# A change to a kernel

A Trainium2 kernel in raw Bass. Each change is traced through the code before it is run; then its result is given, and at the end why.

## The inputs

From the reference program:

~~~python
D_MODEL = 1024
BATCH = 1
SEQ = 128
DEPTH = 2
DEC_BATCH = 1
DEC_SEQ = 512
PAST_LEN = 128
GRID_W = 64
H_A = 6
DA = 32
V_A = 2 * DA
W_B = 256
CONV_W = 3
H_C = 6
NOPE_C = 64
ROPE_C = 32
QK_C = NOPE_C + ROPE_C
V_C = 64
Q_RANK = 192
KV_RANK = 128
IN_COLS = 2 * H_A * 2 * DA + H_A * V_A + 3 * W_B + Q_RANK + KV_RANK + ROPE_C
MIX_W = H_A * V_A + W_B + H_C * V_C
D_FF = 2816
N_EXPERTS = 8
TOP_K = 2
MOE_FF = 1024
N_DENSE = (DEPTH + 1) // 2
N_MOE = DEPTH // 2
ROPE_THETA = 10000.0
Q_BLOCK = 128
EPS = 1e-6
F32 = jnp.float32
kernel_name = 'hybrid_diffattn_shortconv_mla_denoise_step'
~~~

The reference program's inputs, by name, type and shape:

~~~text
x_prompt: float32 [1, 128, 1024]
x_sample: float32 [1, 512, 1024]
cache_diff_k: float32 [1, 2, 128, 6, 2, 32]
cache_diff_v: float32 [1, 2, 128, 6, 64]
cache_mla_ckv: float32 [1, 2, 128, 128]
cache_mla_krope: float32 [1, 2, 128, 32]
c: float32 [1, 1024]
c_ctx: float32 [1024]
w_ada: float32 [2, 1024, 6144]
b_ada: float32 [2, 6144]
norm_mix: float32 [2, 1024]
norm_ffn: float32 [2, 1024]
w_in: float32 [2, 1024, 2272]
qnorm_a: float32 [2, 32]
knorm_a: float32 [2, 32]
lambda_q1: float32 [2, 32]
lambda_k1: float32 [2, 32]
lambda_q2: float32 [2, 32]
lambda_k2: float32 [2, 32]
subln_a: float32 [2, 64]
conv_w: float32 [2, 3, 256]
conv_b: float32 [2, 256]
norm_qa: float32 [2, 192]
w_qb: float32 [2, 192, 576]
norm_kva: float32 [2, 128]
w_kb: float32 [2, 128, 384]
w_vb: float32 [2, 128, 384]
qnorm_c: float32 [2, 96]
knorm_c: float32 [2, 96]
w_out: float32 [2, 1024, 1024]
ffn_w_gate: float32 [1, 1024, 2816]
ffn_w_up: float32 [1, 1024, 2816]
ffn_w_down: float32 [1, 2816, 1024]
router_w: float32 [1, 1024, 8]
moe_w_gate: float32 [1, 8, 1024, 1024]
moe_w_up: float32 [1, 8, 1024, 1024]
moe_w_down: float32 [1, 8, 1024, 1024]
~~~

## The kernel

This version passes the check below. Parts that the changes do not touch are left out, as marked.

~~~python
import math
from contextlib import ExitStack
import numpy as np
import concourse.bass as bass
from concourse import mybir
P = 128
D_MODEL, KC = 1024, 8
CTX, LAT = 128, 512
TOK = CTX + LAT
NT = TOK // P
HALF = TOK // 2
DEPTH = 2
HEADS = 6
DA, VA_W = 32, 64
NOPE, ROPE_W = 64, 32
QK = NOPE + ROPE_W
Q_RANK, KV_RANK = 192, 128
QR = Q_RANK // 2
A_W = HEADS * 2 * DA
W_B = 256
C_W = Q_RANK + KV_RANK + ROPE_W
IN_COLS = 3 * A_W + 3 * W_B + C_W
B_COL = 3 * A_W
C_COL = B_COL + 3 * W_B
D_FF, EXPERTS, MOE_FF = 2816, 8, 1024
GRID_W = 64
EPS = 1e-6
KEYS = 5 * P
KT_TILES = 6
RAW_SLOTS = 4
UNIT = 2048
ADA_COLS = UNIT // KC
ADA_UNITS = 6 * D_MODEL // ADA_COLS
N_ADA = DEPTH * ADA_UNITS
U_CONV, U_QKV, U_LATENT, U_OUT, U_FFN = 0, 3, 11, 12, 16
ROUND = 12
DENSE_ROUNDS = 2
TAIL_FF = D_FF - DENSE_ROUNDS * MOE_FF
TAIL_PAIRS = TAIL_FF // 256
FFN_UNITS = [DENSE_ROUNDS * ROUND + 2 * TAIL_PAIRS + 4, EXPERTS * ROUND]
LAYER_U = [N_ADA, N_ADA + U_FFN + FFN_UNITS[0]]
SMALL_W = HEADS * QK * 2 + 2 * A_W
R_MIX, R_FFN, R_BADA, R_CW, R_CB, R_QA, N_ROWS = 0, 8, 16, 64, 70, 72, 74
G_QA, G_KA, G_SUB, G_KV, G_QC, G_KC, G_W = 0, 32, 64, 128, 256, 352, 448
M_SHIFT1, M_SCALE1, M_GATE1, M_SHIFT2, M_SCALE2, M_GATE2 = 0, 8, 16, 24, 32, 40
NORMS = 31
ITEMS = 2 * HEADS * NT
A_ITEMS = HEADS * NT
SCORES = 3 * HEADS * NT
TURNS = 9 * HEADS
TILE_ORDER = [1, 2, 3, 4, 0]
def products_before(u, parity=None):
    n = 0
    for v in range(N_ADA, u):
        r = v - LAYER_U[v >= LAYER_U[1]]
        if (r < U_QKV or r >= U_OUT) and (parity is None or v % 2 == parity):
            n += 1
    return n
def score_of(j, c):
    return 2 * j + c if j < A_ITEMS else A_ITEMS + j
def comps_of(j):
    return 2 if j < A_ITEMS else 1
def groups_of(h):
    return 6 if h < HEADS else 3
def groups_before(h):
    return 6 * min(h, HEADS) + 3 * max(h - HEADS, 0)
def groups_at(k, place):
    if k < 0 or k % NT > 2 or k // NT + 1 >= 2 * HEADS:
        return None
    h = k // NT + 1
    if groups_of(h) == 6:
        return h, 2 * (k % NT) + place
    return (h, k % NT) if place == 0 else None
class Chain:
    def __init__(self, engine, sem):
        self.engine, self.sem, self.n, self.offset = engine, sem, 0, 0
    def then(self, instruction):
        self.n += 1
        instruction.then_inc(self.sem, 1)
        self.engine.wait_ge(self.sem, self.n + self.offset)
    def begin(self, offset):
        self.start, self.offset = self.n, offset
        return self.n
    def end(self, start, per, trips):
        assert self.n - start == per, (self.n - start, per)
        self.n, self.offset = start + per * trips, 0
def trunk_program(nc, I, O):
    f32, f32r = mybir.dt.float32, mybir.dt.float32r
    ALU, ACT, AX = mybir.AluOpType, mybir.ActivationFunctionType, mybir.AxisListType
    nc_base = (nc.sbuf_base + 31) // 32 * 32
    ctx = ExitStack()
    with ctx:
        def at(name, shape, offset, dt=f32):
            return nc.alloc_sbuf_tensor_at(name, shape, dt, offset=nc_base + offset)
        OFF_X, OFF_RAW, OFF_SPLIT, OFF_H = 0, 20480, 53248, 86016
        OFF_R = OFF_H + 40960
        OFF_QC, OFF_E, OFF_OB = OFF_R + 35328, OFF_R + 46848, OFF_R + 62208
        OFF_U = OFF_R + 67328
        OFF_CN = OFF_U + 3200
        OFF_S = OFF_R + 77568
        xT = at("xT", [P, KC, TOK], OFF_X)
        raw = [at(f"raw{i}", [P, UNIT], OFF_RAW + i * UNIT * 4) for i in range(RAW_SLOTS)]
        split = [at(f"split{i}", [P, 2, UNIT], OFF_SPLIT + i * UNIT * 8, f32r) for i in range(2)]
        H = at("H", [P, 2, KC, TOK], OFF_H, f32r)
        MIX = at("MIX", [P, 2, KC, TOK], OFF_H, f32r)
        VC = at("VC", [P, KT_TILES, A_W], OFF_H)
        PT = [at(f"PT{i}", [P, KEYS], OFF_H + 9216 + 2560 * i) for i in range(2)]
        KCn = at("KCn", [P, KT_TILES, HEADS, QK], OFF_H + 18432)
        OFF_CT = OFF_H + 32256
        CQT = [at(f"CQT{i}", [QR, 2, 2, P], OFF_CT + 3072 * i, f32r) for i in range(2)]
        CKT = [at(f"CKT{i}", [P, 2, P], OFF_CT + 3072 * i + 2048, f32r) for i in range(2)]
        rope_c = at("rope_c", [P, HEADS, ROPE_W], OFF_CT + 6144)
        QA = at("QA", [P, NT, A_W], OFF_R)
        KA = at("KA", [P, KT_TILES, A_W], OFF_R + 7680)
        VA = at("VA", [P, KT_TILES, A_W], OFF_R + 16896)
        rope_a = at("rope_a", [P, A_W], OFF_R + 26112)
        QC = at("QC", [P, NT, HEADS, QK], OFF_QC)
        OC = at("OC", [P, NT, HEADS * QK], OFF_QC)[:, :, 0:A_W]
        WL = at("WL", [P, 2, SMALL_W], OFF_E, f32r)
        E = at("E", [P, 3, 2, KEYS], OFF_E)
        CONV = at("CONV", [P, 2, TOK], OFF_OB)
        UU = at("UU", [P, 2, TOK], OFF_U)
        rstdT = at("rstdT", [P, TOK], OFF_U)
        sqn = at("sqn", [P, HEADS * QK], OFF_U)
        CC = at("CC", [P, KV_RANK + ROPE_W], OFF_U + 2560)
        HM = at("HM", [P, 2, TOK], OFF_U + 5120)
        CN = at("CN", [P, NT, C_W], OFF_CN)
        KS = at("KS", [P, KT_TILES, 2, 4, DA], OFF_U)
        QT = [at(f"QT{s}", [P, 2, TOK], OFF_SPLIT + s * 16384, f32r) for s in range(2)]
        KT = [at(f"KT{s}", [P, 2, KT_TILES * P], OFF_SPLIT + s * 16384 + 5120, f32r) for s in range(2)]
        QS = [at(f"QS{s}", [P, NT, 2, 4, DA], OFF_SPLIT + s * 16384 + 11264) for s in range(2)]
        LT = [at(f"LT{s}", [QK, (NT + KT_TILES) * P], OFF_SPLIT + s * 16384) for s in range(2)]
        ACTB = at("ACTB", [P, 2, KC, TOK], OFF_R, f32r)
        COMB = at("COMB", [P, EXPERTS, TOK], OFF_R + 40960)
        SG = at("SG", [P, 2, TOK], OFF_R + 61440)
        AT = at("AT", [P, 2, TOK], OFF_R + 66560)
        RW = at("RW", [P, KC * EXPERTS], OFF_R + 71680)
        RWS = at("RWS", [P, 2, KC * EXPERTS], OFF_R + 71936, f32r)
        LG = at("LG", [P, NT, EXPERTS], OFF_R + 72448)
        TOP = at("TOP", [P, NT, 8], OFF_R + 72608)
        IDX = at("IDX", [P, NT, 8], OFF_R + 72768, mybir.dt.uint32)
        IDXF = at("IDXF", [P, NT, 8], OFF_R + 72928)
        GT = at("GT", [P, NT, 4], OFF_R + 73088)
        CB = at("CB", [P, 2, NT, EXPERTS], OFF_R + 73184)
        xn = at("xn", [P, NT, D_MODEL], OFF_H)
        VR = at("VR", [P, DEPTH, P], OFF_R)
        CR = at("CR", [2 * KC, P], OFF_R + 1024)
        LB = at("LB", [P, DEPTH, 4, DA], OFF_R + 1536)
        s_off = [OFF_S]
        def small(name, width, dt=f32):
            t = at(name, [P, width], s_off[0], dt)
            s_off[0] += -(-width * 4 // 32) * 32
            return t
        ident, ones = small("ident", P), small("ones", P)
        MOD = small("MOD", DEPTH * 48 * 2)[:, :].rearrange("p (l m v) -> p l m v", l=DEPTH, v=2)
        GS = small("GS", DEPTH * 2 * KC * 2)[:, :].rearrange("p (l n k v) -> p l n k v", l=DEPTH, n=2, v=2)
        VEC = small("VEC", DEPTH * N_ROWS)[:, :].rearrange("p (l r) -> p l r", l=DEPTH)
        ROPE = small("ROPE", 4 * 64)[:, :].rearrange("p (t s d) -> p t s d", t=4, s=2)
        GR = small("GR", DEPTH * G_W)[:, :].rearrange("p (l g) -> p l g", l=DEPTH)
        CSIL = small("CSIL", 2 * KC)[:, :].rearrange("p (v k) -> p k v", v=2)
        CSPLIT = small("CSPLIT", 4 * KC, f32r)[:, :].rearrange("p (k v) -> p k v", k=KC)
        LAM, LTMP = small("LAM", DEPTH), small("LTMP", DEPTH * 2)
        SS, SSC = small("SS", 24), small("SSC", 4)
        RT, RTC = small("RT", 24), small("RTC", 4)
        NT_ = small("NT_", 24)
        NM, SM, RC, CNEG = small("NM", 6), small("SM", 6), small("RC", 6), small("CNEG", 3)
        iota8, eps = small("iota8", 8), small("eps", 1)
        assert nc_base + s_off[0] <= nc.sbuf_usable_end, (nc_base + s_off[0], nc.sbuf_usable_end)
        PS = ctx.enter_context(nc.psum_tensor("PS", [P, 8, 512], f32))
        PSF = PS[:, :, :].rearrange("p b n -> p (b n)")
        names = ("const_ready small_loaded x_loaded x_turned x_stored vec_turned vec_stored silu_c "
                 "silu_hi silu_lo ada_hi ada_out mod_ready lam_in lam_summed lam_exp setup_done "
                 "split_hi split_lo unit_used sq_ready sq_used hm_ready h_hi h_lo "
                 "setA_free setB_free proj_ready proj_free "
                 "nsq_ready nsq_used root_ready x_root eps_ready normed roped cache_loaded stores "
                 "ct_turned ct_hi ct_lo lat_ready lat_q lat_k subln_gained "
                 "stacked turned turn_out scored max_ready exp_ready w_ready pt_ready pt_out o_ready o_stored "
                 "subln_done mix_turned mix_hi mix_lo conv_hi conv_lo act_ready act_hi act_lo "
                 "router_loaded router_hi router_lo logits_ready top_ready top_exp comb_ready comb_turned comb_stored "
                 "y_turned y_storedA y_storedB dve act pool iota_ready").split()
        S = {n: ctx.enter_context(nc.semaphore(n)) for n in names}
        raw_ready = [ctx.enter_context(nc.semaphore(f"raw_ready{i}")) for i in range(RAW_SLOTS)]
        set_free = [S["setA_free"], S["setB_free"]]
        block = ctx.enter_context(nc.Block())
        def raw_count(n):
            extra = sum(32 for l in range(DEPTH)
                        if LAYER_U[l] + U_LATENT <= n
                        and (LAYER_U[l] + U_LATENT - n) % RAW_SLOTS == 0)
            return 16 * (n // RAW_SLOTS + 1) + extra
        def layer_rounds(l):
            return (DENSE_ROUNDS, TAIL_PAIRS) if l == 0 else (EXPERTS, 0)
        V_RANGES = [(0, 0, CTX), (1, CTX, TOK)]
        HALVES = [[(0, 0, CTX), (1, CTX, HALF)], [(1, 0, HALF)]]
        root_at = [l * NORMS + m + 1 for l in range(DEPTH) for m in range(NORMS) if not 2 * NT <= m < 3 * NT]
        def sets(u, r, parity):
            n = products_before(u, parity)
            return n if r is None else r * (ROUND // 2) + n
        @block.sync
        def _(sp):
            def free_slot(n, value=None):
                if n < RAW_SLOTS:
                    return
                sp.wait_ge(S["split_lo"], n - RAW_SLOTS + 1 + (0 if value is None else value))
            def load(n, source, kc, cols, value=None):
                free_slot(n, value)
                dst = raw[n % RAW_SLOTS][:, 0:kc * cols].rearrange("p (k c) -> p k c", k=kc)
                sp.dma_start(dst, source).then_inc(raw_ready[n % RAW_SLOTS], 16)
            def chunks(w):
                return w.rearrange("(k p) n -> p k n", p=P)
# ... lines 210 to 217 left out
                for row, name, n in ((R_MIX, "norm_mix", 8), (R_FFN, "norm_ffn", 8), (R_BADA, "b_ada", 48),
                                     (R_CB, "conv_b", 2)):
                    sp.dma_start(VR[row:row + n, l, :], I[name][l].rearrange("(k p) -> k p", p=P)).then_inc(
                        S["small_loaded"], 16)
                sp.dma_start(VR[R_CW:R_CW + 6, l, :], I["conv_w"][l].rearrange("w (k p) -> (w k) p", p=P)).then_inc(
                    S["small_loaded"], 16)
                sp.dma_start(VR[R_QA:R_QA + 2, l, 0:QR], I["norm_qa"][l].rearrange("(k p) -> k p", p=QR)).then_inc(
                    S["small_loaded"], 16)
            N_COLUMN_LOADS = 2 + 6 * DEPTH
            for l in range(DEPTH):
                w = chunks(I["w_ada"][l])
                for j in range(ADA_UNITS):
                    n = l * ADA_UNITS + j
                    load(n, w[:, :, j * ADA_COLS:(j + 1) * ADA_COLS], KC, ADA_COLS)
            for l in range(DEPTH):
                base = LAYER_U[l]
                w = chunks(I["w_in"][l])
                for j, col in enumerate((B_COL + W_B, B_COL + 2 * W_B, B_COL)):
                    load(base + U_CONV + j, w[:, :, col:col + W_B], KC, W_B)
                for g in range(4):
                    col, width = (g * A_W, A_W) if g < 3 else (C_COL, C_W)
                    for half in range(2):
                        load(base + U_QKV + 2 * g + half, w[:, 4 * half:4 * half + 4, col:col + width], 4, width)
                n = base + U_LATENT
                free_slot(n)
                dst = raw[n % RAW_SLOTS]
                qw = HEADS * QK
                sp.dma_start(dst[0:QR, 0:2 * qw].rearrange("p (k c) -> p k c", k=2),
                             I["w_qb"][l].rearrange("(k p) n -> p k n", p=QR)).then_inc(raw_ready[n % RAW_SLOTS], 16)
                sp.dma_start(dst[:, 2 * qw:2 * qw + A_W], I["w_kb"][l]).then_inc(raw_ready[n % RAW_SLOTS], 16)
                sp.dma_start(dst[:, 2 * qw + A_W:SMALL_W], I["w_vb"][l]).then_inc(raw_ready[n % RAW_SLOTS], 16)
                w = chunks(I["w_out"][l])
                for j in range(4):
# ... lines 251 to 285 left out
        def _(pool):
# ... lines 287 to 296 left out
            for l in range(DEPTH):
                for col, name, n in ((G_QA, "qnorm_a", DA), (G_KA, "knorm_a", DA), (G_SUB, "subln_a", VA_W),
                                     (G_KV, "norm_kva", KV_RANK), (G_QC, "qnorm_c", QK), (G_KC, "knorm_c", QK)):
                    pool.dma_start(GR[:, l, col:col + n], I[name][l:l + 1, :].broadcast_to([P, n])).then_inc(
                        S["lam_in"], 16)
                for i, name in enumerate(("lambda_q1", "lambda_k1", "lambda_q2", "lambda_k2")):
                    pool.dma_start(LB[:, l, i, :], I[name][l:l + 1, :].broadcast_to([P, DA])).then_inc(
                        S["lam_in"], 16)
            pool.dma_start(ROPE[:, :, :, :], I["rope"].rearrange("p (t s d) -> p t s d", t=4, s=2)).then_inc(
                S["lam_in"], 16)
            def gain_rope(l, buf, t, groups, d, col, scratch, rotate):
                x = buf
                gain = GR[:, l, col:col + d].unsqueeze(1).broadcast_to([P, groups, d])
# ... lines 310 to 323 left out
                ch.then(nc.gpsimd.tensor_tensor(tail, tail, cos.unsqueeze(1).broadcast_to([P, groups, ROPE_W]),
                                                ALU.mult))
                nc.gpsimd.tensor_tensor(tail, tail, scratch, ALU.add).then_inc(S["roped"], 1)
            pool.wait_ge(S["setup_done"], 1)
            pool.wait_ge(S["iota_ready"], 8)
            stores = 0
# ... lines 330 to 381 left out
        N_ROW_LOADS = 10 * DEPTH + 1
        def unit_width(l, k):
            if U_QKV <= k < U_LATENT:
                return 4 * (A_W if k < U_QKV + 6 else C_W)
            if l == 0 and k >= U_FFN + DENSE_ROUNDS * ROUND + 2 * TAIL_PAIRS:
                return TAIL_FF // P * 256
            return UNIT
        def mixer_act(A, act, l, base, split_hi, squares, nsq, root):
# ... lines 390 to 438 left out
            def turned_hi(t):
                act.wait_ge(S["ct_turned"], l * KT_TILES + t + 1)
                bank = PS[:, t % 2, :]
                if t < NT:
                    for j in range(2):
                        A.activation(CQT[t % 2][:, 0, j, :], bank[0:QR, j * P:(j + 1) * P], ACT.Identity,
                                     scale=VEC[0:QR, l, R_QA + j:R_QA + j + 1])
                A.copy(CKT[t % 2][:, 0, :], bank[:, 2 * P:3 * P]).then_inc(S["ct_hi"], 1)
            turned_hi(0)
            for t in range(KT_TILES):
# ... lines 449 to 456 left out
                A.copy(KCn[:, t, :, 0:NOPE], PS[:, 4, 0:A_W].rearrange("p (h d) -> p h d", h=HEADS))
                A.copy(VC[:, t, :], PS[:, 5, 0:A_W]).then_inc(S["lat_k"], 1)
                if t < NT:
                    act.wait_ge(S["lat_q"], l * NT + t + 1)
# ... lines 461 to 468 left out
            def turn_out(h, g):
                act.wait_ge(S["turned"], l * TURNS + groups_before(h) + g + 1)
                s = h % 2
                if h < HEADS:
                    dst = (QT[s] if g < 3 else KT[s])[:, :, :].rearrange("p c n -> p (c n)")
                    first, end = 512 * (g % 3), (2 * TOK if g < 3 else 12 * P)
                else:
                    dst, first, end = LT[s], 512 * g, 11 * P
                n = min(512, end - first)
                A.copy(dst[:, first:first + n], PS[0:dst.shape[0], 1, 0:n]).then_inc(S["turn_out"], 1)
            for g in range(6):
                turn_out(0, g)
            for k in range(-2, ITEMS):
                if k + 2 < ITEMS:
                    j = k + 2
                    cols = KEYS if TILE_ORDER[j % NT] else P
                    for c in range(comps_of(j)):
# ... lines 486 to 491 left out
                        else:
                            src = PS[:, bank, 0:P]
                        A.activation(out, src, ACT.Exp, bias=NM[:, m:m + 1], accum_out=SM[:, m:m + 1]).then_inc(
                            S["exp_ready"], 1)
                if (hg := groups_at(k, 0)) is not None:
                    turn_out(*hg)
                if k >= 0:
                    cols = KEYS if TILE_ORDER[k % NT] else P
                    act.wait_ge(S["pt_ready"], l * ITEMS + k + 1)
                    A.copy(PT[k % 2][:, 0:cols], PSF[:, 3072:3072 + cols]).then_inc(S["pt_out"], 1)
                if (hg := groups_at(k, 1)) is not None:
                    turn_out(*hg)
            act.wait_ge(S["o_stored"], (l + 1) * 60)
            split_hi(base + U_OUT)
            A.copy(MIX[:, 0, 3:5, :], CONV[:, :, :]).then_inc(S["conv_hi"], 1)
            for t in range(NT):
                squares(QA[:, t, :], A_W).then_inc(S["nsq_ready"], 1)
# ... lines 509 to 519 left out
            if l == 1:
                act.dma_start(RW[:, :].rearrange("p (k e) -> p k e", e=EXPERTS),
                              I["router_w"][0].rearrange("(k p) e -> p k e", p=P)).then_inc(S["router_loaded"], 16)
                act.wait_ge(S["router_loaded"], 16)
                A.copy(RWS[:, 0, :], RW[:, :]).then_inc(S["router_hi"], 1)
        def ffn_act(A, act, l, base, split_hi):
            rounds, tail = layer_rounds(l)
            acts0 = 0 if l == 0 else 4 * DENSE_ROUNDS + TAIL_PAIRS
            def round_(r, u0, pairs, extra, ahead):
                d_pairs, d_u = extra
                for k in range(2 * pairs + 4):
                    if k < 2 * pairs:
                        j = k // 2
                        if k % 2 == 0:
                            act.wait_ge(S["unit_used"], u0 + k + 1 + d_u)
                            act.wait_ge(set_free[1], sets(u0 + k, r, 1))
                            A.activation(SG[:, :, :].rearrange("p c (h n) -> p (c h) n", h=2), PS[:, 0:4, 0:HALF],
                                         ACT.Silu).then_inc(set_free[0], 1)
                        else:
# ... lines 539 to 542 left out
                            if j == 0:
                                act.wait_ge(S["unit_used"], u0 + d_u)
                            A.copy(ACTB[:, 0, 2 * j:2 * j + 2, :], AT[:, :, :]).then_inc(S["act_hi"], 1)
                    if k + 2 < 2 * pairs + 4 or ahead:
                        split_hi(u0 + k + 2, r)
# ... lines 548 to 556 left out
        def _(act):
            A = nc.scalar
            def split_hi(u, r=None):
                du = 0 if r is None else r * ROUND
                n = u
                act.wait_ge(raw_ready[n % RAW_SLOTS], raw_count(n) + (0 if r is None else r * (ROUND // RAW_SLOTS * 16)))
                if u >= 2:
                    act.wait_ge(S["unit_used"], u - 1 + du)
                k = u - LAYER_U[u >= LAYER_U[1]]
                src = raw[n % RAW_SLOTS]
                if k == U_LATENT:
                    qw = 2 * HEADS * QK
                    A.copy(WL[0:QR, 0, 0:qw], src[0:QR, 0:qw])
                    A.copy(WL[:, 0, qw:SMALL_W], src[:, qw:SMALL_W]).then_inc(S["split_hi"], 1)
                    return
                w = unit_width(int(u >= LAYER_U[1]), k)
                A.copy(split[u % 2][:, 0, 0:w], src[:, 0:w]).then_inc(S["split_hi"], 1)
            act.wait_ge(S["vec_stored"], 1)
            A.activation(CSIL, CSIL, ACT.Silu).then_inc(S["silu_c"], 1)
            act.wait_ge(S["silu_c"], 1)
            A.copy(CSPLIT[:, :, 0:2], CSIL).then_inc(S["silu_hi"], 1)
            act.wait_ge(S["lam_summed"], 1)
            A.activation(LTMP[:, :], LTMP[:, :], ACT.Exp).then_inc(S["lam_exp"], 1)
            for u in range(RAW_SLOTS):
                split_hi(u)
            with act.Fori(0, N_ADA // RAW_SLOTS - 1) as i:
                for s in range(RAW_SLOTS):
                    n = RAW_SLOTS + s
                    act.wait_ge(raw_ready[s], raw_count(n) + i * 16)
                    act.wait_ge(S["unit_used"], n - 1 + i * RAW_SLOTS)
                    A.copy(split[s % 2][:, 0, :], raw[s][:, :]).then_inc(S["split_hi"], 1)
            act.wait_ge(S["setup_done"], 1)
            act.wait_ge(S["eps_ready"], 1)
            split_hi(N_ADA)
            split_hi(N_ADA + 1)
            nsq = [0]
            def squares(src, n, g=None, accum=None):
                if nsq[0]:
                    act.wait_ge(S["nsq_used"], nsq[0])
                ins = A.activation(sqn[:, 0:n] if g is None else sqn[:, 0:n].rearrange("p (g d) -> p g d", g=g), src,
                                   ACT.Square, **({} if accum is None else {"accum_out": accum}))
                return ins
            nroot = [0]
            def root(g, d):
                m = nroot[0] % 2
                act.wait_ge(S["nsq_used"], root_at[nroot[0]])
                sums = SS[:, 12 * m:12 * m + g]
                A.activation(RT[:, 12 * m:12 * m + g], sums, ACT.Sqrt).then_inc(S["root_ready"], 1)
                nroot[0] += 1
            for l in range(DEPTH):
                base = LAYER_U[l]
                for norm in range(2):
# ... lines 609 to 612 left out
                    else:
                        last = base if norm == 0 else base + U_FFN
                        for s in range(2):
                            act.wait_ge(set_free[s], products_before(last, s))
                    for kc in range(KC):
                        if kc >= 2:
# ... lines 619 to 621 left out
                    A.activation(rstdT[:, :].rearrange("p (h n) -> p h n", h=2), PS[:, 0:2, 0:HALF], ACT.Sqrt,
                                 bias=eps[:, :], scale=1.0 / D_MODEL).then_inc(S["x_root"], 1)
                    if q == 0:
                        act.wait_ge(S["mod_ready"], 2)
                    for kc in range(KC):
                        act.wait_ge(S["hm_ready"], q * KC + kc + 1)
# ... lines 628 to 638 left out
            for t in range(NT):
                act.wait_ge(S["y_turned"], 2 * t + 1)
                A.copy(xn[:, t, 0:512], PS[:, 0, :]).then_inc(S["y_storedA"], 1)
        def mixer_dve(V, dve, ch, l, base, split_lo, sums, finish, refine, nsq):
            for g in range(4):
                split_lo(base + U_QKV + 2 * g + 2)
# ... lines 645 to 664 left out
            def turned_lo(t):
                dve.wait_ge(S["ct_hi"], l * KT_TILES + t + 1)
                bank = PS[:, t % 2, :]
                if t < NT:
                    for j in range(2):
                        V.scalar_tensor_tensor(out=CQT[t % 2][:, 1, j, :], in0=bank[0:QR, j * P:(j + 1) * P],
                                               scalar=VEC[0:QR, l, R_QA + j:R_QA + j + 1],
                                               in1=CQT[t % 2][:, 0, j, :].bitcast(f32), op0=ALU.mult, op1=ALU.subtract)
                V.tensor_tensor(CKT[t % 2][:, 1, :], bank[:, 2 * P:3 * P], CKT[t % 2][:, 0, :].bitcast(f32),
                                ALU.subtract).then_inc(S["ct_lo"], 1)
# ... lines 675 to 685 left out
            for k in range(-2, ITEMS + 1):
                if k + 2 < ITEMS:
                    j = k + 2
                    for c in range(comps_of(j)):
# ... lines 690 to 694 left out
                        else:
                            src, ax = PS[:, bank, 0:P], AX.X
                        V.tensor_reduce(NM[:, m:m + 1], src, op=ALU.max, axis=ax, negate=True).then_inc(
                            S["max_ready"], 1)
                if 0 <= k + 1 < ITEMS:
# ... lines 700 to 737 left out
        def router_dve(V, dve, ch):
# ... lines 739 to 756 left out
            ch.then(ins)
            V.tensor_tensor(CB[:, 0, :, :], CB[:, 0, :, :], CB[:, 1, :, :], ALU.add).then_inc(S["comb_ready"], 1)
            flat = COMB[:, :, :].rearrange("p e n -> p (e n)")
            for g in range(10):
                dve.wait_ge(S["comb_turned"], g + 1)
                V.tensor_copy(flat[:, 512 * g:512 * g + 512], PS[:, g % 8, :]).then_inc(S["comb_stored"], 1)
        def ffn_dve(V, dve, ch, l, base, split_lo, gated_add):
            rounds, tail = layer_rounds(l)
            acts0 = 0 if l == 0 else 4 * DENSE_ROUNDS + TAIL_PAIRS
            def round_(r, e, u0, pairs, extra, ahead):
                d_pairs, d_u = extra
                n_units = 2 * pairs + 4
                for k in range(n_units):
                    if k < 2 * pairs:
                        j = k // 2
                        if k % 2:
                            dve.wait_ge(S["unit_used"], u0 + k + 1 + d_u)
                            dve.wait_ge(set_free[0], sets(u0 + k - 1, r, 0) + 1)
                            at_ = AT[:, :, :].rearrange("p c (h n) -> p (c h) n", h=2)
# ... lines 776 to 786 left out
                    else:
                        dve.wait_ge(S["unit_used"], u0 + k + 1 + d_u)
                        gated_add(l, M_GATE2, u0 + k, 2 * (k - 2 * pairs))
                    if k + 2 < n_units or ahead:
# ... lines 791 to 800 left out
        def _(dve):
            V = nc.vector
            ch = Chain(dve, S["dve"])
            def split_lo(u, r=None):
                n = u
                dve.wait_ge(S["split_hi"], u + 1 + (0 if r is None else r * ROUND))
                k = u - LAYER_U[u >= LAYER_U[1]]
                src = raw[n % RAW_SLOTS]
                if k == U_LATENT:
                    qw = 2 * HEADS * QK
                    V.tensor_tensor(WL[0:QR, 1, 0:qw], src[0:QR, 0:qw], WL[0:QR, 0, 0:qw].bitcast(f32), ALU.subtract)
                    V.tensor_tensor(WL[:, 1, qw:SMALL_W], src[:, qw:SMALL_W], WL[:, 0, qw:SMALL_W].bitcast(f32),
                                    ALU.subtract).then_inc(S["split_lo"], 1)
                    return
                w = unit_width(int(u >= LAYER_U[1]), k)
                V.tensor_tensor(split[u % 2][:, 1, 0:w], src[:, 0:w], split[u % 2][:, 0, 0:w].bitcast(f32),
                                ALU.subtract).then_inc(S["split_lo"], 1)
            for i in range(2 * NT):
                t, half = i // 2, i % 2
# ... lines 820 to 824 left out
            V.tensor_copy(CSIL, PS[:, 2, 2 * P:2 * P + 2 * KC].rearrange("p (v k) -> p k v", v=2)).then_inc(
                S["vec_stored"], 1)
            dve.wait_ge(S["lam_in"], 16 * N_ROW_LOADS)
            ch.then(V.tensor_tensor(LB[:, :, 0:4:2, :], LB[:, :, 0:4:2, :], LB[:, :, 1:4:2, :], ALU.mult))
            V.tensor_reduce(LTMP[:, :].rearrange("p (l i) -> p l i", l=DEPTH), LB[:, :, 0:4:2, :], op=ALU.add,
                            axis=AX.X).then_inc(S["lam_summed"], 1)
            for l in range(DEPTH):
                l_init = 0.8 - 0.6 * math.exp(-0.3 * l)
                for col, n, factor in ((G_QA, DA, DA ** -0.5), (G_SUB, VA_W, 1.0 - l_init), (G_QC, QK, QK ** -0.5)):
                    V.tensor_scalar(GR[:, l, col:col + n], GR[:, l, col:col + n], float(factor), None, ALU.mult)
            dve.wait_ge(S["lam_exp"], 1)
            for l in range(DEPTH):
                l_init = 0.8 - 0.6 * math.exp(-0.3 * l)
                ch.then(V.tensor_tensor(LAM[:, l:l + 1], LTMP[:, 2 * l + 1:2 * l + 2], LTMP[:, 2 * l:2 * l + 1],
                                        ALU.subtract))
                ins = V.tensor_scalar(LAM[:, l:l + 1], LAM[:, l:l + 1], float(-l_init), None, ALU.add)
            ins.then_inc(S["setup_done"], 1)
            def modulation_out(l, m, s, j):
                dve.wait_ge(S["unit_used"], j + 1)
                out = MOD[:, l, bass.ds(m, 2), :]
                both = PS[:, 4 + s, 0:8].rearrange("p (m a v) -> p m a v", m=2, a=2)
                bias = VEC[:, l, bass.ds(R_BADA + m, 2)].unsqueeze(2).broadcast_to([P, 2, 2])
                V.tensor_tensor(out, both[:, :, 0, :], bias, ALU.add).then_inc(S["ada_hi"], 1)
                dve.wait_ge(S["ada_hi"], j + 1)
                V.tensor_tensor(out, both[:, :, 1, :], out, ALU.add).then_inc(S["ada_out"], 1)
            dve.wait_ge(S["silu_hi"], 1)
            V.tensor_tensor(CSPLIT[:, :, 2:4], CSIL, CSPLIT[:, :, 0:2].bitcast(f32), ALU.subtract).then_inc(
                S["silu_lo"], 1)
            split_lo(0)
            split_lo(1)
            for l in range(DEPTH):
                last = l == DEPTH - 1
                trips = ADA_UNITS // RAW_SLOTS - last
                with dve.Fori(0, trips) as i:
                    for s in range(RAW_SLOTS):
                        n = l * ADA_UNITS + s + 2
                        dve.wait_ge(S["split_hi"], n + 1 + i * RAW_SLOTS)
                        V.tensor_tensor(split[s % 2][:, 1, :], raw[n % RAW_SLOTS][:, :],
                                        split[s % 2][:, 0, :].bitcast(f32), ALU.subtract).then_inc(S["split_lo"], 1)
                        modulation_out(l, 2 * (i * RAW_SLOTS + s), s, l * ADA_UNITS + s + i * RAW_SLOTS)
                if last:
                    for s in range(RAW_SLOTS):
                        j = ADA_UNITS - RAW_SLOTS + s
                        split_lo(l * ADA_UNITS + j + 2)
                        modulation_out(l, 2 * j, s, l * ADA_UNITS + j)
            dve.wait_ge(S["ada_out"], N_ADA)
            for norm, m in ((0, M_SCALE1), (1, M_SCALE2)):
                ch.then(V.tensor_scalar(GS[:, :, norm, :, :], MOD[:, :, m:m + KC, :], 1.0, None, ALU.add))
                first = (R_MIX, R_FFN)[norm]
                g = VEC[:, :, first:first + KC].unsqueeze(3).broadcast_to([P, DEPTH, KC, 2])
                V.tensor_tensor(GS[:, :, norm, :, :], GS[:, :, norm, :, :], g, ALU.mult).then_inc(S["mod_ready"], 1)
            dve.wait_ge(S["mod_ready"], 2)
            nsq = [0]
            def refine(r, root_, mean, tmp):
                ch.then(V.reciprocal(r, root_))
                ch.then(V.tensor_tensor(tmp, r, r, ALU.mult))
                ch.then(V.scalar_tensor_tensor(out=tmp, in0=tmp, scalar=-0.5, in1=mean, op0=ALU.mult, op1=ALU.mult))
                ch.then(V.scalar_tensor_tensor(out=r, in0=tmp, scalar=1.5, in1=r, op0=ALU.add, op1=ALU.mult))
            nroot = [0, 0]
            def sums(g, d, former=None):
                if former is not None:
                    dve.wait_ge(*former)
                dve.wait_ge(S["nsq_ready"], nsq[0] + 1)
                nsq[0] += 1
                m = nroot[0] % 2
                s_ = SS[:, 12 * m:12 * m + g]
                ch.then(V.tensor_reduce(s_, sqn[:, 0:g * d].rearrange("p (g d) -> p g d", g=g), op=ALU.add, axis=AX.X))
                V.tensor_scalar(s_, s_, 1.0 / d, EPS, ALU.mult, ALU.add).then_inc(S["nsq_used"], 1)
                nroot[0] += 1
            def finish(x):
                g, d = x.shape[1], x.shape[2]
                m = nroot[1] % 2
                nroot[1] += 1
                dve.wait_ge(S["root_ready"], nroot[1])
                r = RT[:, 12 * m:12 * m + g]
                refine(r, r, SS[:, 12 * m:12 * m + g], NT_[:, 12 * m:12 * m + g])
                return V.tensor_tensor(x, x, r.unsqueeze(2).broadcast_to([P, g, d]), ALU.mult)
            def gated_add(l, gate, u, chunks):
                for c in range(2):
                    for hf in range(2):
                        for v, a, b in HALVES[hf]:
                            k = chunks + c
                            x = xT[:, k, hf * HALF + a:hf * HALF + b]
                            ins = V.scalar_tensor_tensor(out=x, in0=PS[:, 4 * (u % 2) + 2 * c + hf, a:b],
                                                         scalar=MOD[:, l, gate + k, v:v + 1], in1=x,
                                                         op0=ALU.mult, op1=ALU.add)
                ins.then_inc(set_free[u % 2], 1)
            for l in range(DEPTH):
                base = LAYER_U[l]
                for norm in range(2):
# ... lines 915 to 939 left out
                    if norm == 0:
                        split_lo(base + 2)
                        dve.wait_ge(S["unit_used"], base + 2)
                        dve.wait_ge(S["setA_free"], products_before(base, 0) + 1)
                        uu = UU[:, :, :].rearrange("p c (h n) -> p (c h) n", h=2)
# ... lines 945 to 947 left out
                        for c in range(2):
# ... lines 949 to 951 left out
                            for a, b, w in ((0, CTX, CTX), (CTX, TOK, GRID_W)):
# ... lines 953 to 956 left out
                                ch.then(V.scalar_tensor_tensor(out=dst[:, :, 0:w - 1], in0=src[:, :, 1:w],
                                                               scalar=tap[2], in1=dst[:, :, 0:w - 1], op0=ALU.mult,
                                                               op1=ALU.add))
                        dve.wait_ge(S["unit_used"], base + 3)
                        cv = CONV[:, :, :].rearrange("p c (h n) -> p (c h) n", h=2)
                        V.tensor_tensor(cv, cv, PS[:, 0:4, 0:HALF], ALU.mult).then_inc(set_free[0], 1)
                        split_lo(base + 4)
                        mixer_dve(V, dve, ch, l, base, split_lo, sums, finish, refine, nsq)
                        for j in range(4):
                            u = base + U_OUT + j
                            dve.wait_ge(S["unit_used"], u + 1)
                            gated_add(l, M_GATE1, u, 2 * j)
                            split_lo(u + 2)
# ... lines 970 to 976 left out
        def mixer_pe(T, pe, l, base, turn, product):
# ... lines 978 to 983 left out
            for g in range(4):
                w_ = A_W if g < 3 else C_W
                for half in range(2):
                    u = base + U_QKV + 2 * g + half
                    pe.wait_ge(S["split_lo"], u + 1)
                    W = split[u % 2][:, :, 0:4 * w_].rearrange("p s (k n) -> p s k n", k=4)
                    for t in range(NT):
# ... lines 991 to 998 left out
                        if half == 1 and t < NT - 1:
                            ins.then_inc(S["proj_ready"], 1)
                    ins.then_inc(S["unit_used"], 1)
            pe.wait_ge(S["proj_free"], (l + 1) * 20)
            def turn_c(t):
                if t >= 2:
                    pe.wait_ge(S["ct_lo"], l * KT_TILES + t - 1)
                if t < NT:
                    pe.wait_ge(S["nsq_used"], l * NORMS + 2 * NT + t + 1)
                    for j in range(2):
                        turn(PS[0:QR, t % 2, j * P:(j + 1) * P], CN[:, t, j * QR:(j + 1) * QR])
                    kv = CN[:, t, Q_RANK:Q_RANK + KV_RANK]
                else:
                    pe.wait_ge(S["cache_loaded"], (l + 1) * 64)
                    kv = CC[:, 0:KV_RANK]
                turn(PS[:, t % 2, 2 * P:3 * P], kv).then_inc(S["ct_turned"], 1)
# ... lines 1015 to 1038 left out
            pe.sem_inc(S["unit_used"], 1)
# ... lines 1040 to 1144 left out
            def round_(r, u0, pairs, kd, d_pairs):
                for k in range(2 * pairs + 4):
                    u = u0 + k
                    free = products_before(u, u % 2)
                    pe.wait_ge(set_free[u % 2], free if r is None else r * (ROUND // 2) + free)
                    if k == 2 * pairs:
                        pe.wait_ge(S["act_lo"], acts0 + pairs + d_pairs)
                    product(u, KC if k < 2 * pairs else kd, H if k < 2 * pairs else ACTB, r)
# ... lines 1153 to 1158 left out
        def _(pe):
            T = nc.tensor
            def turn(out, in_):
                return T.transpose(out, in_, ident[0:in_.shape[0], 0:in_.shape[0]])
            def product(u, k_chunks, A, r=None, cols=256):
                pe.wait_ge(S["split_lo"], u + 1 + (0 if r is None else r * ROUND))
                W = split[u % 2][:, :, 0:k_chunks * cols].rearrange("p s (k n) -> p s k n", k=k_chunks)
                for c in range(2):
                    for k in range(k_chunks):
                        for w, a in ((0, 0), (0, 1), (1, 0)):
                            for hf in range(2):
                                ins = T.matmul(PS[:, 4 * (u % 2) + 2 * c + hf, 0:HALF],
                                               W[:, w, k, c * P:(c + 1) * P], A[:, a, k, hf * HALF:(hf + 1) * HALF],
                                               start=(k == 0 and w == 0 and a == 0),
                                               stop=(k == k_chunks - 1 and w == 1))
                ins.then_inc(S["unit_used"], 1)
            pe.wait_ge(S["const_ready"], 3)
            pe.wait_ge(S["x_loaded"], 16 * NT)
            for i in range(2 * NT):
                if i >= 2:
                    pe.wait_ge(S["x_stored"], i - 1)
                for k in range(4):
                    kc = 4 * (i % 2) + k
                    ins = turn(PS[:, i % 2, k * P:(k + 1) * P], xn[:, i // 2, kc * P:(kc + 1) * P])
                ins.then_inc(S["x_turned"], 1)
            pe.wait_ge(S["small_loaded"], 16 * (2 + 6 * DEPTH))
            for l in range(DEPTH):
                turn(PS[:, 2, l * P:(l + 1) * P], VR[:, l, :])
            turn(PS[:, 2, 2 * P:2 * P + 2 * KC], CR[:, :]).then_inc(S["vec_turned"], 1)
            pe.wait_ge(S["silu_lo"], 1)
            per = ADA_COLS // P
            def modulation(i, first):
                for s in range(RAW_SLOTS):
                    pe.wait_ge(S["split_lo"], s + 1 + i * RAW_SLOTS)
                    if not first:
                        pe.wait_ge(S["ada_out"], s + 1 - RAW_SLOTS + i * RAW_SLOTS)
                    W = split[s % 2][:, :, :].rearrange("p a (k n) -> p a k n", k=KC)
                    for c in range(per):
                        for k in range(KC):
                            for a in range(2):
                                ins = T.matmul(PS[:, 4 + s, 4 * c:4 * c + 4], W[:, a, k, c * P:(c + 1) * P],
                                               CSPLIT[:, k, :], start=(k == 0 and a == 0), stop=(k == KC - 1 and a == 1))
                    ins.then_inc(S["unit_used"], 1)
            modulation(0, True)
            with pe.Fori(1, N_ADA // RAW_SLOTS) as i:
                modulation(i, False)
            pe.wait_ge(S["ada_out"], N_ADA)
            for l in range(DEPTH):
                base = LAYER_U[l]
                for norm in range(2):
                    q = 2 * l + norm
                    for kc in range(KC):
                        pe.wait_ge(S["sq_ready"], q * KC + kc + 1)
                        for hf in range(2):
                            ins = T.matmul(PS[:, hf, 0:HALF], ones[:, :], HM[:, kc % 2, hf * HALF:(hf + 1) * HALF],
                                           start=(kc == 0), stop=(kc == KC - 1))
                        ins.then_inc(S["sq_used"], 1)
                    pe.wait_ge(S["h_lo"], (q + 1) * KC)
                    if norm == 0:
# ... lines 1218 to 1230 left out
_INPUTS = ["x_prompt", "x_sample", "cache_diff_k", "cache_diff_v", "cache_mla_ckv", "cache_mla_krope", "c", "c_ctx",
# ... lines 1232 to 1235 left out
_OUTPUTS = [("y_prompt", (1, CTX, D_MODEL)), ("y_sample", (1, LAT, D_MODEL)),
            ("new_diff_k", (1, DEPTH, CTX, HEADS, 2, DA)), ("new_diff_v", (1, DEPTH, CTX, HEADS, VA_W)),
            ("new_mla_ckv", (1, DEPTH, CTX, KV_RANK)), ("new_mla_krope", (1, DEPTH, CTX, ROPE_W))]
def rope_table():
    n = ROPE_W // 4
    inv = np.power(np.float32(10000.0), -np.arange(n, dtype=np.float32) / np.float32(n)).astype(np.float32)
    t = np.arange(LAT)
    out = np.zeros((LAT, 2, 2, 2, n), np.float32)
    for half, pos in enumerate((t // GRID_W, t % GRID_W)):
        ang = pos.astype(np.float32)[:, None] * inv[None, :]
        out[:, 0, half, 0] = out[:, 0, half, 1] = np.cos(ang)
        out[:, 1, half, 0], out[:, 1, half, 1] = -np.sin(ang), np.sin(ang)
    return np.ascontiguousarray(out.reshape(4, P, 64).transpose(1, 0, 2).reshape(P, 256))
def kernel(**inputs):
# ... lines 1250 to 1253 left out
    for name in _INPUTS:
        a = np.ascontiguousarray(inputs[name])
        arrays["in_" + name] = a
        I[name] = nc.dram_tensor("in_" + name, a.shape, mybir.dt.from_np(a.dtype), kind="ExternalInput").ap()
    table = rope_table()
    arrays["in_rope"] = table
    I["rope"] = nc.dram_tensor("in_rope", table.shape, mybir.dt.float32, kind="ExternalInput").ap()
    for name, shape in _OUTPUTS:
        O[name] = nc.dram_tensor("out_" + name, shape, mybir.dt.float32, kind="ExternalOutput").ap()
# ... lines 1263 to 1266 left out
~~~

## The check

Each version is built for the chip and then run in the instruction-level simulator with its race detector on. The run must end, and the outputs must be finite and agree with the reference within bounds. A version can fail by a data race, a semaphore race, a deadlock, NaN or inf, wrong values, a read of memory that it has not written, or a refusal by the build. The simulator fills memory that was never written with NaN and refuses most reads of bytes that still belong to an earlier tile.

## Change 1, to the kernel above

~~~diff
--- before.py
+++ after.py
@@ -29,8 +29,9 @@
 KT_TILES = 6
 RAW_SLOTS = 4
 UNIT = 2048
-ADA_COLS = UNIT // KC
-ADA_UNITS = 6 * D_MODEL // ADA_COLS
+ADA_COLS = 512
+ADA_BLOCKS = 6 * D_MODEL // ADA_COLS
+ADA_UNITS = 2 * ADA_BLOCKS
 N_ADA = DEPTH * ADA_UNITS
 U_CONV, U_QKV, U_LATENT, U_OUT, U_FFN = 0, 3, 11, 12, 16
 ROUND = 12
@@ -123,6 +124,7 @@
         rstdT = at("rstdT", [P, TOK], OFF_U)
         sqn = at("sqn", [P, HEADS * QK], OFF_U)
         CC = at("CC", [P, KV_RANK + ROPE_W], OFF_U + 2560)
+        ROWS = at("ROWS", [4, 2, ADA_COLS], OFF_U)
         HM = at("HM", [P, 2, TOK], OFF_U + 5120)
         CN = at("CN", [P, NT, C_W], OFF_CN)
         KS = at("KS", [P, KT_TILES, 2, 4, DA], OFF_U)
@@ -159,6 +161,7 @@
         GR = small("GR", DEPTH * G_W)[:, :].rearrange("p (l g) -> p l g", l=DEPTH)
         CSIL = small("CSIL", 2 * KC)[:, :].rearrange("p (v k) -> p k v", v=2)
         CSPLIT = small("CSPLIT", 4 * KC, f32r)[:, :].rearrange("p (k v) -> p k v", k=KC)
+        SEL = small("SEL", 2)[0:4, :]
         LAM, LTMP = small("LAM", DEPTH), small("LTMP", DEPTH * 2)
         SS, SSC = small("SS", 24), small("SSC", 4)
         RT, RTC = small("RT", 24), small("RTC", 4)
@@ -169,7 +172,7 @@
         PS = ctx.enter_context(nc.psum_tensor("PS", [P, 8, 512], f32))
         PSF = PS[:, :, :].rearrange("p b n -> p (b n)")
         names = ("const_ready small_loaded x_loaded x_turned x_stored vec_turned vec_stored silu_c "
-                 "silu_hi silu_lo ada_hi ada_out mod_ready lam_in lam_summed lam_exp setup_done "
+                 "silu_hi silu_lo rows_out mod_turned ada_out mod_ready lam_in lam_summed lam_exp setup_done "
                  "split_hi split_lo unit_used sq_ready sq_used hm_ready h_hi h_lo "
                  "setA_free setB_free proj_ready proj_free "
                  "nsq_ready nsq_used root_ready x_root eps_ready normed roped cache_loaded stores "
@@ -227,8 +230,8 @@
             for l in range(DEPTH):
                 w = chunks(I["w_ada"][l])
                 for j in range(ADA_UNITS):
-                    n = l * ADA_UNITS + j
-                    load(n, w[:, :, j * ADA_COLS:(j + 1) * ADA_COLS], KC, ADA_COLS)
+                    first, col = KC // 2 * (j % 2), j // 2 * ADA_COLS
+                    load(l * ADA_UNITS + j, w[:, first:first + KC // 2, col:col + ADA_COLS], KC // 2, ADA_COLS)
             for l in range(DEPTH):
                 base = LAYER_U[l]
                 w = chunks(I["w_in"][l])
@@ -577,14 +580,23 @@
             A.copy(CSPLIT[:, :, 0:2], CSIL).then_inc(S["silu_hi"], 1)
             act.wait_ge(S["lam_summed"], 1)
             A.activation(LTMP[:, :], LTMP[:, :], ACT.Exp).then_inc(S["lam_exp"], 1)
-            for u in range(RAW_SLOTS):
-                split_hi(u)
+            def rows_out(b, bb):
+                act.wait_ge(S["unit_used"], 2 * b + 2)
+                A.copy(ROWS[:, bb, :], PS[0:4, 4 + bb, :]).then_inc(S["rows_out"], 1)
+            split_hi(0)
+            split_hi(1)
             with act.Fori(0, N_ADA // RAW_SLOTS - 1) as i:
                 for s in range(RAW_SLOTS):
-                    n = RAW_SLOTS + s
-                    act.wait_ge(raw_ready[s], raw_count(n) + i * 16)
+                    n = s + 2
+                    act.wait_ge(raw_ready[n % RAW_SLOTS], raw_count(n) + i * 16)
                     act.wait_ge(S["unit_used"], n - 1 + i * RAW_SLOTS)
-                    A.copy(split[s % 2][:, 0, :], raw[s][:, :]).then_inc(S["split_hi"], 1)
+                    A.copy(split[s % 2][:, 0, :], raw[n % RAW_SLOTS][:, :]).then_inc(S["split_hi"], 1)
+                    if s % 2 == 0:
+                        rows_out(2 * i + s // 2, s // 2)
+            split_hi(N_ADA - 2)
+            rows_out(N_ADA // 2 - 2, 0)
+            split_hi(N_ADA - 1)
+            rows_out(N_ADA // 2 - 1, 1)
             act.wait_ge(S["setup_done"], 1)
             act.wait_ge(S["eps_ready"], 1)
             split_hi(N_ADA)
@@ -839,14 +851,12 @@
                                         ALU.subtract))
                 ins = V.tensor_scalar(LAM[:, l:l + 1], LAM[:, l:l + 1], float(-l_init), None, ALU.add)
             ins.then_inc(S["setup_done"], 1)
-            def modulation_out(l, m, s, j):
-                dve.wait_ge(S["unit_used"], j + 1)
-                out = MOD[:, l, bass.ds(m, 2), :]
-                both = PS[:, 4 + s, 0:8].rearrange("p (m a v) -> p m a v", m=2, a=2)
-                bias = VEC[:, l, bass.ds(R_BADA + m, 2)].unsqueeze(2).broadcast_to([P, 2, 2])
-                V.tensor_tensor(out, both[:, :, 0, :], bias, ALU.add).then_inc(S["ada_hi"], 1)
-                dve.wait_ge(S["ada_hi"], j + 1)
-                V.tensor_tensor(out, both[:, :, 1, :], out, ALU.add).then_inc(S["ada_out"], 1)
+            def modulation_out(l, b, bb):
+                dve.wait_ge(S["mod_turned"], l * ADA_BLOCKS + b + 1)
+                bias = VEC[:, l, bass.ds(R_BADA + 4 * b, 4)].unsqueeze(2).broadcast_to([P, 4, 2])
+                V.tensor_tensor(MOD[:, l, bass.ds(4 * b, 4), :], PS[:, 6 + bb, 0:8].rearrange("p (m v) -> p m v", v=2),
+                                bias, ALU.add).then_inc(S["ada_out"], 1)
+            V.tensor_tensor(SEL[:, :], ident[0:4, 0:2], ident[0:4, 2:4], ALU.add).then_inc(S["silu_lo"], 1)
             dve.wait_ge(S["silu_hi"], 1)
             V.tensor_tensor(CSPLIT[:, :, 2:4], CSIL, CSPLIT[:, :, 0:2].bitcast(f32), ALU.subtract).then_inc(
                 S["silu_lo"], 1)
@@ -854,26 +864,27 @@
             split_lo(1)
             for l in range(DEPTH):
                 last = l == DEPTH - 1
-                trips = ADA_UNITS // RAW_SLOTS - last
-                with dve.Fori(0, trips) as i:
+                with dve.Fori(0, ADA_UNITS // RAW_SLOTS - last) as i:
                     for s in range(RAW_SLOTS):
                         n = l * ADA_UNITS + s + 2
                         dve.wait_ge(S["split_hi"], n + 1 + i * RAW_SLOTS)
                         V.tensor_tensor(split[s % 2][:, 1, :], raw[n % RAW_SLOTS][:, :],
                                         split[s % 2][:, 0, :].bitcast(f32), ALU.subtract).then_inc(S["split_lo"], 1)
-                        modulation_out(l, 2 * (i * RAW_SLOTS + s), s, l * ADA_UNITS + s + i * RAW_SLOTS)
-                if last:
-                    for s in range(RAW_SLOTS):
-                        j = ADA_UNITS - RAW_SLOTS + s
-                        split_lo(l * ADA_UNITS + j + 2)
-                        modulation_out(l, 2 * j, s, l * ADA_UNITS + j)
-            dve.wait_ge(S["ada_out"], N_ADA)
+                        if s % 2 == 0:
+                            modulation_out(l, 2 * i + s // 2, s // 2)
+            split_lo(N_ADA - 2)
+            modulation_out(l, ADA_BLOCKS - 2, 0)
+            split_lo(N_ADA - 1)
+            modulation_out(l, ADA_BLOCKS - 1, 1)
+            dve.wait_ge(S["ada_out"], N_ADA // 2)
             for norm, m in ((0, M_SCALE1), (1, M_SCALE2)):
                 ch.then(V.tensor_scalar(GS[:, :, norm, :, :], MOD[:, :, m:m + KC, :], 1.0, None, ALU.add))
                 first = (R_MIX, R_FFN)[norm]
                 g = VEC[:, :, first:first + KC].unsqueeze(3).broadcast_to([P, DEPTH, KC, 2])
                 V.tensor_tensor(GS[:, :, norm, :, :], GS[:, :, norm, :, :], g, ALU.mult).then_inc(S["mod_ready"], 1)
             dve.wait_ge(S["mod_ready"], 2)
+            split_lo(N_ADA)
+            split_lo(N_ADA + 1)
             nsq = [0]
             def refine(r, root_, mean, tmp):
                 ch.then(V.reciprocal(r, root_))
@@ -1185,24 +1196,30 @@
             for l in range(DEPTH):
                 turn(PS[:, 2, l * P:(l + 1) * P], VR[:, l, :])
             turn(PS[:, 2, 2 * P:2 * P + 2 * KC], CR[:, :]).then_inc(S["vec_turned"], 1)
-            pe.wait_ge(S["silu_lo"], 1)
-            per = ADA_COLS // P
+            pe.wait_ge(S["silu_lo"], 2)
             def modulation(i, first):
                 for s in range(RAW_SLOTS):
+                    bb, half = s // 2, s % 2
                     pe.wait_ge(S["split_lo"], s + 1 + i * RAW_SLOTS)
-                    if not first:
-                        pe.wait_ge(S["ada_out"], s + 1 - RAW_SLOTS + i * RAW_SLOTS)
-                    W = split[s % 2][:, :, :].rearrange("p a (k n) -> p a k n", k=KC)
-                    for c in range(per):
-                        for k in range(KC):
-                            for a in range(2):
-                                ins = T.matmul(PS[:, 4 + s, 4 * c:4 * c + 4], W[:, a, k, c * P:(c + 1) * P],
-                                               CSPLIT[:, k, :], start=(k == 0 and a == 0), stop=(k == KC - 1 and a == 1))
+                    W = split[half][:, :, :].rearrange("p a (k n) -> p a k n", k=KC // 2)
+                    for k in range(KC // 2):
+                        for a in range(2):
+                            ins = T.matmul(PS[0:4, 4 + bb, :], CSPLIT[:, 4 * half + k, :], W[:, a, k, :],
+                                           start=(s % 2 == 0 and k == 0 and a == 0),
+                                           stop=(half == 1 and k == KC // 2 - 1 and a == 1))
                     ins.then_inc(S["unit_used"], 1)
+                    if half:
+                        pe.wait_ge(S["rows_out"], bb + 1 + 2 * i)
+                        if not first:
+                            pe.wait_ge(S["ada_out"], bb - 1 + 2 * i)
+                        for c in range(4):
+                            ins = T.matmul(PS[:, 6 + bb, 2 * c:2 * c + 2], ROWS[:, bb, c * P:(c + 1) * P], SEL[:, :],
+                                           start=True, stop=True)
+                        ins.then_inc(S["mod_turned"], 1)
             modulation(0, True)
             with pe.Fori(1, N_ADA // RAW_SLOTS) as i:
                 modulation(i, False)
-            pe.wait_ge(S["ada_out"], N_ADA)
+            pe.wait_ge(S["ada_out"], N_ADA // 2)
             for l in range(DEPTH):
                 base = LAYER_U[l]
                 for norm in range(2):
~~~

### Trace

**Step 1. The diff in order.**
- Constants: `ADA_COLS` goes from 256 to 512, `ADA_BLOCKS` = 12 is new, `ADA_UNITS` = 24 and `N_ADA` = 48.
- `ROWS` is [4, 2, 512] f32 at `OFF_U`, 4096 bytes. `SEL` is a small tensor on partitions 0 to 3.
- Semaphores: `ada_hi` goes; `rows_out` and `mod_turned` come.
- Sync loads: each unit is four K chunks by 512 columns.
- ACT: two units primed instead of four, loop shifted by two units, `rows_out` copies from banks 4 and 5.
- DVE: `SEL` built, `modulation_out` reads banks 6 and 7, tail and units 48, 49 rearranged.
- PE: CSPLIT becomes stationary and weights moving; a second matmul turns rows into columns; waits on `silu_lo` and `ada_out` change.

**Step 2. Unit numbering.** Old `ADA_UNITS` was 6144/256 = 24, so `N_ADA` stays 48 and `LAYER_U` does not move. Both layer bases are even, so `j % 2`, `u % 2` and PE's `half` agree. Unit j carries chunks `4*(j%2)` to +3, columns from `j//2*512`. The raw view is 4*512 = 2048, exactly `UNIT`. PE reads it as `(k n)` with k = 4 and pairs it with `CSPLIT[:, 4 * half + k, :]`. The K indices match.

**Step 3. ACT loop.** `split_hi(0)` and `split_hi(1)` come first, then 11 trips. Trip 0 handles units 2, 3, 4, 5 on slots 2, 3, 0, 1. `raw_count` gives 16, 16, 32, 32, each rising by 16 per trip. Trip 5 handles 22 to 25; unit 22 needs 16+80 = 96 = 16*(22//4+1). Trip 10 handles 42 to 45, and the tail does 46 and 47. Reuse wait for unit n is `unit_used >= n-1`, meaning unit n-2 was consumed. No unit is skipped or doubled.

**Step 4. DVE loop.** Units 0 and 1, then layer 0 in six trips covers 2 to 25, layer 1 in five covers 26 to 45. The tail covers 46 and 47, then `split_lo(N_ADA)` and `split_lo(N_ADA + 1)` cover 48 and 49. The old tail ended at j+2 = 25, i.e. 24+25 = 49, so the later `split_lo(base + 2)` still begins at 50. After the loop `l` is 1, so the tail blocks are layer 1 blocks 10 and 11. Counts close.

**Step 5. Can the three engines block each other?** Take global block B.
- PE needs `split_lo` 2B+2, then waits `rows_out >= B+1`.
- ACT issues that copy after `split_hi(2B+2)`, which needs only `unit_used >= 2B+1`, then `unit_used >= 2B+2`. PE has incremented both before it waits.
- DVE has done `split_lo(2B+1)` before `split_lo(2B+2)`, then waits `mod_turned >= B+1`, which PE gives after `rows_out`.
- Raw for unit 2B+2 needs `split_lo >= 2B-1`, long met.

At B = 23, ACT does `split_hi(47)` before `rows_out(23, 1)`, DVE does `split_lo(47)` before its last modulation, and PE reaches 48. Units 48 and 49 on ACT come after, waiting `setup_done`, already signalled, and `eps_ready`, which the old order also needed before unit 48. No cycle.

**Step 6. PSUM reuse.** Is bank 4+bb overwritten during ACT's read? PE waits `rows_out >= B+1` right after block B, so no later group starts before that read completes. Bank 6+bb for block B was last read for B-2; `ada_out >= bb-1+2*i` equals B-1, which includes block B-2. For B = 2 the value is 1, for B = 3 it is 2. DVE may read bank 7 while PE writes bank 6; these are different banks. Blocks 0 and 1 need no wait because earlier turns used banks 0, 1 and 2.

**Step 7. Accumulation bits.** The group in bank 4+bb has one start, at s even, k = 0, a = 0, and spans both units. Turn matmuls go elsewhere and only after the second unit. The Trainium skill's PSUM page says a first-matmul flag clears bits over a whole bank, not data. The four turns in bank 6+bb each start and stop alone on separate columns, so earlier columns keep their data.

**Step 8. Values.** Output rows are hi v0, hi v1, lo v0, lo v1, each already summed over both weight parts. `SEL[k, v] = ident[k, v] + ident[k, v+2]` is one at k = v and k = v+2, so the turn adds hi and lo. Output columns `2c+v` match `"p (m v)"`. Block b holds chunks 4b to 4b+3, matching both `MOD` and `R_BADA + 4*b`.

**Step 9. Legality.** Main matmul: stationary [128, 4] f32r, moving [128, 512] f32r, output [4, 512], one bank. Turn: stationary [4, 128] f32, moving [4, 2] f32, both from partition 0, output [128, 2]. ACT and DVE access PSUM at f32. SEL's two inputs start on the same partition.

**Step 10. First writes.** DVE's read of `ident` follows its wait in the x turns, whose PE producer waited `const_ready >= 3`. SEL and CSPLIT low parts each raise `silu_lo` from DVE; PE needs 2, hence both. `ROWS` is fully written by the copy before `rows_out` lets PE read.

**Step 11. ROWS rewriting and aliases.** ACT writes `ROWS[:, bb, :]` for B after `unit_used >= 2B+2`. PE's turns for B-2 precede that matmul in program order, and the skill's TensorE page says matmuls complete in program order. The span `OFF_U` to +4096 aliases UU, rstdT, sqn, CC, KS and part of CN. HM begins at +5120, clear. rstdT is written after PE's norm matmuls, past the last turn. CC's load is in omitted lines, but CC also lies inside UU (5120 bytes), which layer 0's convolution writes later than all this; an early CC load would already lose its data. CN and KS hold later projections.

**Step 12. Space.** OFF_S = 204544. Small tensors add 8096 with SEL's 32, giving 212640 plus `nc_base`. The usable size of 208 KiB is 212992, leaving 352 bytes for the base. Its value is not printed; the passing version had 32 bytes more, so only a base that just fitted there would fail. A narrow residual risk.

**Step 13. Removed waits.** The `ada_hi` wait ordered a two-part add into MOD; now one add remains. The final waits at `N_ADA // 2` = 24 equal 24 blocks on both DVE and PE, so GS reads complete MOD data and banks 4 to 7 are free.

**Step 14. Weighing.** No fault was found. The riskiest access is ACT's rewrite of `ROWS` over shared bytes, closed by `act.wait_ge(S["unit_used"], 2 * b + 2)` with PE's order. The forecast is a pass, with slight doubt over the space base and the omitted CC load.

Verdict before the run: it passes the check (chance of passing: 88 in 100).

### Result

The version passed the check.

## Why change 1 passed

A near version deadlocked:

~~~text
DeadlockException: Deadlock detected!
simulate(): machine quiescent with 54 timeline(s) still parked — deadlock:
  core 0 I-1172: parked on SemWait { wait: SyncWait { sync_type: semaphore, id: 120, ant_name: Some("unit_used"), wait_mode: sem_ge_imm, wait_value: Some(49), wait_reg: None }, receive_overhead_ns: 8 }
  core 0 I-255: parked on SemWait { wait: SyncWait { sync_type: semaphore, id: 119, ant_name: Some("split_lo"), wait_mode: sem_ge_imm, wait_value: Some(49), wait_reg: None }, receive_overhead_ns: 0 }
[cut]
~~~

From that version to this one:

~~~diff
--- before.py
+++ after.py
@@ -884,4 +884,6 @@
                 V.tensor_tensor(GS[:, :, norm, :, :], GS[:, :, norm, :, :], g, ALU.mult).then_inc(S["mod_ready"], 1)
             dve.wait_ge(S["mod_ready"], 2)
+            split_lo(N_ADA)
+            split_lo(N_ADA + 1)
             nsq = [0]
             def refine(r, root_, mean, tmp):
~~~

The change could most easily have broken where the DVE hands over from modulation units to layer 0's first units. The old DVE tail ran `split_lo(l * ADA_UNITS + j + 2)` with j from 20 to 23, so it produced units 46 to 49. The new tail makes only 46 and 47. The added `split_lo(N_ADA)` and `split_lo(N_ADA + 1)` restore 48 and 49.

The near version lacked those two calls. Its `split_lo` then stops at 48, while PE's `product` for unit 48 waits for 49, and so does sync's `free_slot` for the load of unit 52: the message's I-255 is one of these two waits. `mixer_act` waits for `unit_used` at `base + 1` = 49 before it reaches `split_hi(50)`: I-1172, likely ACT. PE never uses unit 48, and DVE's next call, `split_lo(base + 2)`, waits for `split_hi` at 51, which `split_hi(50)` must give, so neither wait can end. The 54 parked timelines are cut, so the engines are inferred.

The deciding rule comes from the code: every unit that a later wait counts needs its own increment, and `split_lo` counts units in order.

The other new handshakes hold. PE waits on `rows_out` after both halves of a block, and on `ada_out` at `bb - 1 + 2 * i` before it rewrites bank 6+bb. ACT rewrites `ROWS` only after `unit_used` reaches `2 * b + 2`, which follows PE's reads for block b-2, matmuls completing in program order by the Trainium skill's TensorE page.

On a chip. No chip run of this version is shown, and a pass in the simulator leaves that open.

The trace in hindsight. The forecast was right. Step 4 decided it: it counted units 2 to 25, 26 to 45, 46 and 47, then 48 and 49, and compared that with the old tail's end at 49. That is exactly the place where the near version stops. Step 11's list of aliases leaves out `AT`, which spans `OFF_R + 66560` to `OFF_R + 71680` and so covers `ROWS`; it is harmless, since `AT` belongs to the feed-forward rounds, long after the last turn. Step 5's `eps_ready`, step 10's DVE wait in the x turns and step 11's CC load rested on left-out lines. Step 12's 212640 bytes recounts, with 352 left under an assumed end of 212992. The result settles the space doubt, since the build accepted it, and no race over the CC bytes was reported in the simulator. Step 14 named `ROWS` as the riskiest access; the step 4 handover was the tighter one.

To carry over. When a software-pipelined loop's tail is rewritten, list the unit numbers that each engine produces, prologue to first unit of the next phase, and check that the old tail's prefetched units are still produced before the wait that counts them.
